# Transformer block: pooling and windowed-attention mixing, then a squared-ReLU MLP

A Trainium2 kernel in Tile, and a series of changes to it. Each change is traced through the code, then its result is given.

The kernel normalises 1024 rows in row tiles of 128, mixes them by pooling windows and windowed attention, projects back, and runs a squared-ReLU MLP with a final norm. Most fp32 products are three TensorE matmuls on a high and a low part: ScalarE copies the high part and VectorE, or in places GpSimd, subtracts to get the low part, and the tail keeps such subtractions waiting in `lows`. The MLP's first product is built from seven block products for each of 16 column pairs, accumulated in the eight banks of `psum2` and stored to `us` in DRAM, from which the second product reads. Much of the attention and early MLP work lives in `k4` and `kb`; `first.close()` gives that space back and `wr`, `sp_` and `u2` take it. Dependences between tiles order the engines, and from `tc.manual_schedule()` on each engine takes its instructions in the order in which the code writes them.

## The inputs

The reference program's inputs, by name, type and shape:

~~~text
x: float32 [1, 1024, 1024]
norm_mix_g: float32 [1, 1024]
w_in: float32 [1, 1024, 2048]
w_pool: float32 [1, 4, 128, 128]
pool_scale: float32 [1, 512]
rpb: float32 [1, 8, 15, 31]
w_out: float32 [1, 1024, 1024]
norm_mlp_g: float32 [1, 1024]
w_up: float32 [1, 1024, 4096]
w_down: float32 [1, 4096, 1024]
final_g: float32 [1024]
~~~

## The kernel

This version passes the check below. Parts that the changes do not touch are left out, as marked.

~~~python
from contextlib import ExitStack
import concourse.bass as bass
import concourse.tile as tile
from concourse import mybir
from concourse.masks import make_identity
from concourse._compat import with_exitstack
F32 = mybir.dt.float32
F32R = mybir.dt.float32r
AF = mybir.ActivationFunctionType
ALU = mybir.AluOpType
PSUM = bass.MemoryType.PSUM
DRAM = bass.MemoryType.DRAM
P = 128
T = 1024
D = 1024
DFF = 4096
NC8 = 8
HALF = 512
WINDOWS = (2, 4, 8, 16)
GW = 64
EPS = 1e-6
BIG = 1e30
BANDS = ((0, 24, 0), (8, 32, 1), (24, 32, 1), (40, 24, 2))
WIDTHS = (24, 32, 24)
WOFF = (0, 24, 56)
WSUM = 80
KR = 12
NPAIR = 16
NARROW, WIDE = 13, 3
EARLY = 3
LOADS, CUTS, STAGGERED = 10, 4, 4
@with_exitstack
def block_kernel(ctx, tc, x, norm_mix_g, w_in, w_pool, pool_scale, rpb, w_out,
                 norm_mlp_g, w_up, w_down, final_g, out):
    nc = tc.nc
    x = x[0]
    w_in = w_in[0]
    w_pool = w_pool[0]
    rpb = rpb[0]
    w_out = w_out[0]
    w_up = w_up[0]
    w_down = w_down[0]
    out = out[0]
    pad0 = ctx.enter_context(tc.tile_pool(name="pad0", bufs=1))
    pad0.tile([P, 88], F32, name="padding0")
    const = ctx.enter_context(tc.tile_pool(name="const", bufs=1))
    dram = ctx.enter_context(tc.tile_pool(name="dram", bufs=1, space=DRAM))
    banks = [tc.tile_pool(name="psum", bufs=2, space=PSUM), tc.tile_pool(name="psum2", bufs=8, space=PSUM)]
    firstp = ExitStack()
    psum = [firstp.enter_context(banks[0])]
    small = ctx.enter_context(tc.tile_pool(name="small", bufs=4))
    pad1 = ctx.enter_context(tc.tile_pool(name="pad1", bufs=1))
    pad1.tile([P, 80], F32, name="padding1")
    ka = ctx.enter_context(tc.tile_pool(name="ka", bufs=2, side="right", reuse_waits="tile"))
    k2 = ctx.enter_context(tc.tile_pool(name="k2", bufs=5, side="right"))
    first = ExitStack()
    kb = first.enter_context(tc.tile_pool(name="kb", bufs=2, side="right"))
    k4 = first.enter_context(tc.tile_pool(name="k4", bufs=1, side="right"))
    def bank(tag):
        return psum[0].tile([P, 512], F32, tag=tag, name=f"ps_{tag}")
    def t2(name, dt=F32):
        return k2.tile([P, 512], dt, tag="k2", name=name)
    def t4(name, dt=F32):
        return k4.tile([P, 1024], dt, tag="k4", name=name, bufs=NARROW)
    def t4w(name, n=1040):
        return k4.tile([P, 1152], F32, tag="k4w", name=name, bufs=WIDE)[:, :n]
    def t16(pool, name):
        return pool.tile([P, 4096], F32R, tag="k16", name=name)
    def r32(ap):
        return ap.bitcast(F32)
    ident = const.tile([P, P], F32, name="ident")
    make_identity(nc, ident)
    mhalf = const.tile([P, 1], F32, name="mhalf")
    nc.gpsimd.memset(mhalf, -0.5)
    psc = const.tile([P, 4], F32, name="psc")
    ef = const.tile([P, 4, 16], F32, name="ef")
    for g, w in enumerate(WINDOWS):
        for t in range(w // 2):
            nc.gpsimd.memset(ef[:, g, t:t + 1], w / (t + w // 2))
        for i in range(w // 2 - 1):
            nc.gpsimd.memset(ef[:, g, 8 + i:9 + i], w / (w - 1 - i))
    def split(hi, lo, src, lo_eng=None):
        nc.scalar.copy(out=hi, in_=src)
        (lo_eng or nc.vector).tensor_tensor(out=lo, in0=src, in1=r32(hi), op=ALU.subtract)
    def rstd(ssq):
        ms = small.tile([P, 1], F32, tag="ms", name="ms")
        if len(ssq) == 2:
            nc.gpsimd.tensor_scalar(out=ms, in0=ssq[0], scalar1=ssq[1], scalar2=EPS,
                                    op0=ALU.add, op1=ALU.add)
        else:
            nc.gpsimd.tensor_scalar(out=ms, in0=ssq[0], scalar1=EPS, scalar2=None, op0=ALU.add)
        rs = small.tile([P, 1], F32, tag="rs", name="rs")
        nc.gpsimd.tensor_tensor(out=rs, in0=ms, in1=mhalf, op=ALU.pow)
        return rs
    def sumsq(src, scratch):
        ssq = small.tile([P, 1], F32, tag="ssq", name="ssq")
        nc.scalar.activation(out=scratch, in_=src, func=AF.Square, scale=D ** -0.5, accum_out=ssq)
        return ssq
    def normed(src, gs, hn):
        n = D // len(gs)
        cuts = [slice(k * n, (k + 1) * n) for k in range(len(gs))]
        rs = rstd([sumsq(src[:, c], hn[:, c]) for c in cuts])
        for c, g in zip(cuts, gs):
            nc.vector.scalar_tensor_tensor(out=hn[:, c], in0=src[:, c], scalar=rs, in1=g,
                                           op0=ALU.mult, op1=ALU.mult)
    def transposed(hn, hi, lo, t0, tags):
        for g in range(2):
            pt = bank(tags[g])
            for k in range(4):
                c = 4 * g + k
                nc.tensor.transpose(pt[:, k * P:(k + 1) * P], hn[:, c * P:(c + 1) * P], ident)
            split(hi[g][:, :, t0:t0 + P], lo[g][:, :, t0:t0 + P],
                  pt.rearrange("p (k t) -> p k t", k=4))
    def three(ps, wh, wl, ah, al, first, last, more=False):
        nc.tensor.matmul(ps, wh, ah, start=first, stop=False, skip_group_check=more)
        yield
        nc.tensor.matmul(ps, wh, al, start=False, stop=False, skip_group_check=more)
        yield
        nc.tensor.matmul(ps, wl, ah, start=False, stop=last, skip_group_check=more)
        yield
    later = []
    def step(k):
        if later and k % 4 == 0:
            later.pop(0)()
    def flush():
        while later:
            later.pop(0)()
    def run(steps):
        for k, _ in enumerate(steps):
            step(k)
    def quads(ts):
        return [t.rearrange("p (c t) -> p c t", c=4) for t in ts]
    vd = dram.tile([T, HALF], F32, name="vd")
    ad = dram.tile([T, D], F32, name="ad")
    di = dram.tile([8, 5, 16, KR, WSUM], F32, name="di")
    df = dram.tile([8, 8, 16, 8, WSUM], F32, name="df")
    x2 = dram.tile([T, D], F32, name="x2")
    us = [dram.tile([NPAIR, P, HALF], F32, name=f"us{i}") for i in range(7)]
    def pieces(hi, lo, src, n, eng=None):
        w = src.shape[1] // n
        for k in range(n):
            sl = slice(k * w, (k + 1) * w)
            later.append(lambda sl=sl: split(hi[:, sl], lo[:, sl], src[:, sl], lo_eng=eng))
    def fetch(col):
        raw = t4("wraw").rearrange("p (c n) -> p c n", c=NC8)
        nc.sync.dma_start(out=raw, in_=w_in[:, col:col + P].rearrange("(c p) n -> p c n", p=P))
        wh = t4("wh", F32R).rearrange("p (c n) -> p c n", c=NC8)
        wl = t4("wl", F32R).rearrange("p (c n) -> p c n", c=NC8)
        return wh, wl, raw
    hh, hl = zip(*[quads([t16(k, "hh"), t16(k, "hl")]) for k in (ka, kb)])
    with ExitStack() as pv:
        vp = pv.enter_context(tc.tile_pool(name="vp", bufs=1))
        hp_ = pv.enter_context(tc.tile_pool(name="hn", bufs=2))
        wvh = vp.tile([P, NC8, HALF], F32R, name="wvh")
        wvl = vp.tile([P, NC8, HALF], F32R, name="wvl")
        gb = vp.tile([P, D], F32, name="gb")
        ones = vp.tile([1, P], F32, name="ones")
        grow = vp.tile([1, D], F32, name="grow")
        xts, raws = [], []
        def load_x(tt, parts=1):
            xt = t4("xt")
            n = D // parts
            for k in range(parts):
                nc.sync.dma_start(out=xt[:, k * n:(k + 1) * n],
                                  in_=x[tt * P:(tt + 1) * P, k * n:(k + 1) * n])
            xts.append(xt)
        tb = pv.enter_context(tc.tile_pool(name="tb", bufs=1))
        p0 = tb.tile([8, 15, 72], F32, name="p0")
        strip = tb.tile([P, 15, 32], F32, name="strip")
        nc.gpsimd.memset(ones, 1.0)
        nc.vector.memset(p0, 0.0)
        nc.scalar.dma_start(out=grow, in_=norm_mix_g)
        load_x(0, 2)
        for i in range(4):
            raw = (t4w("wvraw", 1024) if i < WIDE else t4("wvraw")).rearrange("p (c n) -> p c n", c=2)
            nc.sync.dma_start(out=raw, in_=w_in[2 * i * P:2 * (i + 1) * P, 1536:2048]
                              .rearrange("(c p) n -> p c n", p=P))
            raws.append(raw)
            if i == 1:
                load_x(1)
        nc.sync.dma_start(out=p0[:, :, 32:63], in_=rpb)
        with nc.allow_non_contiguous_dma(reason="512 scales"):
            nc.sync.dma_start(out=psc, in_=pool_scale.rearrange("o (g p) -> p (o g)", p=P))
# ... lines 184 to 188 left out
        def norm_x(tt):
            hn = hp_.tile([P, D], F32, tag="hn", name="hn")
            normed(xts[tt], gps if tt == 0 else [gb], hn)
            return hn
        def project_v(tt):
            tsl = slice(tt * P, (tt + 1) * P)
            ps = bank("pp")
            for c in range(NC8):
                g, k = divmod(c, 4)
                run(three(ps, hh[g][:, k, tsl], hl[g][:, k, tsl], wvh[:, c, :], wvl[:, c, :],
                          c == 0, c == NC8 - 1))
            vs = t2("vs")
            nc.scalar.copy(out=vs, in_=ps)
            nc.sync.dma_start(out=vd[tsl, :], in_=vs)
        transposed(norm_x(0), hh, hl, 0, ("S", "T"))
        for nh, ps in enumerate(gps):
            nc.scalar.copy(out=gb[:, nh * HALF:(nh + 1) * HALF], in_=ps)
        nc.vector.tensor_scalar(out=p0, in0=p0, scalar1=-1.0, scalar2=None, op0=ALU.mult)
        for b in range(16):
            nc.sync.dma_start(out=strip[8 * b:8 * b + 8], in_=p0[:, :, 39 - b:71 - b])
        for c in range(NC8):
            split(wvh[:, c, :], wvl[:, c, :], raws[c // 2][:, c % 2, :])
        tf = tb.tile([P, 15, WSUM], F32, name="tf")
        ti = tb.tile([P, 16, WSUM], F32, name="ti")
# ... lines 213 to 218 left out
                def keep(lo, hi, cm, cs, base):
                    nc.gpsimd.affine_select(
                        out=tf[:, :, o + lo:o + hi], in_=tf[:, :, o + lo:o + hi],
                        pattern=[[0, 15], [cs, hi - lo]], base=base + cs * lo,
                        channel_multiplier=cm, compare_op=ALU.is_ge, fill=BIG)
# ... lines 224 to 233 left out
        def store_tables():
            for s in range(4, 9):
                nc.sync.dma_start(out=di[:, s - 4].rearrange("h b r c -> b h (r c)"),
                                  in_=ti[:, 8 - s:8 - s + KR, :])
            for a in (0, 1, 2, 3, 5, 6, 7):
                nc.sync.dma_start(out=df[:, a].rearrange("h b r c -> b h (r c)"),
                                  in_=tf[:, 7 - a:15 - a, :])
# ... lines 241 to 248 left out
        def loaded():
            flush()
            w = weights.pop(0)
            if weights:
                pieces(*weights[0], 2, nc.gpsimd)
            if cols:
                weights.append(fetch(cols.pop(0)))
            return w
# ... lines 257 to 283 left out
    def pool_group(g, loaded):
# ... lines 285 to 293 left out
        wg = k2.tile([P, 512], F32, tag="k2", name="wr")[:, :P]
        nc.sync.dma_start(out=wg, in_=w_pool[g])
        wgs = k2.tile([P, 512], F32R, tag="k2", name="wgs")
        plh, pll = [], []
        sums = [u, t4w("ps0")]
        def first():
            nc.vector.tensor_tensor(out=sums[1][:, 1:1040], in0=u[:, 0:1039], in1=u[:, 1:1040], op=ALU.add)
        def double(k, lo, hi):
            s, d = sums[-1], t4w("ps1")
            nc.vector.tensor_tensor(out=d[:, lo:hi], in0=s[:, lo - k:hi - k], in1=s[:, lo + k:hi + k], op=ALU.add)
            sums.append(d)
        def mean():
            s = sums[-1]
            nl, nr = w // 2, w // 2 - 1
            nc.vector.tensor_tensor(out=s[:, 8:8 + nl], in0=s[:, 8:8 + nl], in1=ef[:, g, 0:nl], op=ALU.mult)
            if nr:
                nc.vector.tensor_tensor(out=s[:, 1032 - nr:1032], in0=s[:, 1032 - nr:1032],
                                        in1=ef[:, g, 8:8 + nr], op=ALU.mult)
            nc.vector.scalar_tensor_tensor(out=u[:, 8:1032], in0=s[:, 8:1032], scalar=1.0 / w,
                                           in1=u[:, 8:1032], op0=ALU.mult, op1=ALU.subtract)
        def weights_split():
            split(wgs[:, :P], wgs[:, P:2 * P], wg)
        def parts(k):
            if k == 0:
                plh.append(t4("plh", F32R))
                pll.append(t4("pll", F32R))
            sl = slice(k * HALF, (k + 1) * HALF)
            split(plh[0][:, sl], pll[0][:, sl], u[:, 8 + k * HALF:8 + (k + 1) * HALF])
# ... lines 322 to 327 left out
        later.extend(chain + [mean, weights_split, lambda: parts(0), lambda: parts(1)])
        def last():
            mixed[g] = t4("mx")
            for th in range(2):
                sl = slice(th * HALF, (th + 1) * HALF)
                ps = bank("pp")
                yield from three(ps, wgs[:, :P], wgs[:, P:2 * P], plh[0][:, sl], pll[0][:, sl], True, True)
                nc.scalar.activation(out=mixed[g][:, sl], in_=ps, func=AF.Copy, scale=psc[:, g:g + 1])
        return last
    with ExitStack() as pt_:
        bp = pt_.enter_context(tc.tile_pool(name="bp", bufs=1))
        qk = pt_.enter_context(tc.tile_pool(name="qk", bufs=12))
        sp = pt_.enter_context(tc.tile_pool(name="sp", bufs=4))
        bias = {}
        for e in range(2):
            for rb in range(2):
                bt = bp.tile([P, KR, WSUM], F32, name=f"bias{e}{rb}")
                nc.gpsimd.memset(bt, BIG)
                bias[e, rb] = bt
        def load_bias(h, e, rb):
            bt = bias[e, rb]
            if rb == 0:
                nc.sync.dma_start(out=bt[64:128], in_=di[h, 0:4].rearrange("s b r c -> (s b) r c"))
                nc.sync.dma_start(out=bt[0:64, 0:8, :], in_=df[h, 0:4].rearrange("s b r c -> (s b) r c"))
            else:
                nc.sync.dma_start(out=bt[0:80], in_=di[h].rearrange("s b r c -> (s b) r c"))
                nc.sync.dma_start(out=bt[80:128, 4:12, :], in_=df[h, 5:8].rearrange("s b r c -> (s b) r c"))
        def load_v(hp, j):
            c0, w, _ = BANDS[j]
            raw = t2("vraw").rearrange("p (c n) -> p c n", c=4)
            for c in range(4):
                src = bass.AP(vd.tensor, vd.offset + (c * 4 * GW + c0) * HALF + hp * P,
                              [[GW * HALF, 4], [HALF, w], [1, P]])
                nc.sync.dma_start(out=raw[:4 * w, c, :], in_=src)
            return raw
        def split_v(raw, j):
            w = BANDS[j][1]
            vhl = t4("vhl", F32R).rearrange("p (c s d) -> p c s d", c=4, s=4)
            split(vhl[:4 * w, :, 0:4:3, :], vhl[:4 * w, :, 1:3, :],
                  raw[:4 * w].rearrange("p c (e d) -> p c e d", e=2), lo_eng=nc.gpsimd)
            return vhl
        def tq(name):
            return qk.tile([P, T], F32R, tag="qk", name=name)
        def side(e):
            return slice(64 * e, 64 * e + 64), slice(64 - 64 * e, 128 - 64 * e)
        ready = {}
        def project_qk(hp, loaded, last_first=False):
# ... lines 375 to 406 left out
            else:
                for th in range(2):
                    ps = bank("pp")
                    yield from project(wgt, [(th, ps)])
                    evac(th, ps)
        tiles = [(hp, j, e, rb) for hp in range(4) for j in range(4) for e in range(2) for rb in range(2)]
        bs, vraw, vhls, state = [], {}, {}, {}
        def scores(i):
            hp, j, e, rb = tiles[i]
            q1, k1, kl = ready[hp]
            c0, w, jt = BANDS[j]
            n = KR * w
            ks = (slice(4 * rb, 4 * rb + KR), slice(c0, c0 + w))
            qt = q1[e][:, (2 * j + rb) * P:(2 * j + rb + 1) * P]
            ps = bank("S")
# ... lines 422 to 425 left out
            s = sp.tile([P, 384], F32, tag="s", name="s")
            mn = small.tile([P, 1], F32, tag="mn", name="mn")
            nc.vector.tensor_tensor_reduce(
                out=s[:, :n].rearrange("p (r c) -> p r c", c=w),
                in0=ps[:, :n].rearrange("p (r c) -> p r c", c=w),
                in1=bias[e, rb][:, :, WOFF[jt]:WOFF[jt] + w],
                scale=1.0, scalar=3e38, op0=ALU.add, op1=ALU.min, accum_out=mn)
            if j == 3 and hp < 3:
                load_bias(2 * hp + 2 + e, e, rb)
            return s, mn
        def softmax(i, s, mn):
            n = KR * BANDS[tiles[i][1]][1]
            sm = small.tile([P, 1], F32, tag="sm", name="sm")
            nc.scalar.activation(out=s[:, :n], in_=s[:, :n], func=AF.Exp,
                                 bias=mn, scale=-1.0, accum_out=sm)
            ri = small.tile([P, 1], F32, tag="ri", name="ri")
            nc.vector.reciprocal(out=ri, in_=sm)
            nc.gpsimd.tensor_scalar(out=s[:, :n], in0=s[:, :n], scalar1=ri,
                                    scalar2=1.0, op0=ALU.mult, op1=ALU.mult)
        def turned(i, s):
            w = BANDS[tiles[i][1]][1]
            pt = bank("T")
            for c in range(3):
                nc.tensor.transpose(pt[:4 * w, c * P:(c + 1) * P], s[:, c * 4 * w:(c + 1) * 4 * w], ident)
            pth = sp.tile([P, 3, 2, P], F32R, tag="pth", name="pth", bufs=2)
            split(pth[:4 * w, :, 0, :], pth[:4 * w, :, 1, :],
                  pt[:4 * w, :3 * P].rearrange("p (c q) -> p c q", c=3))
            return pth
        def values(i, pth):
            hp, j, e, rb = tiles[i]
            w = BANDS[j][1]
            if rb == 0:
                state["po"] = bank("O")
            po = state["po"]
            for c in range(3):
                nc.tensor.matmul(po[:, 256 * rb:256 * rb + 256],
                                 vhls[hp, j][:4 * w, c + rb, 2 * e:2 * e + 2, :],
                                 pth[:4 * w, c, :, :], start=(c == 0), stop=(c == 2))
            return po
        def gathered(i, po):
            hp, j, e, rb = tiles[i]
            if rb == 0:
                return
            me, ot = side(e)
            pov = po.rearrange("p (r l q) -> p r l q", r=2, l=2)
            o1 = sp.tile([P, 2, P], F32, tag="o1", name="o1", bufs=2)
# ... lines 472 to 477 left out
        def wo_half(i):
            wos[i] = t16(ka, "woh"), t16(ka, "wol")
            for c in range(4):
                wo_chunk(i, c)
        def wo_chunk(i, c):
            raw = t4("woraw")
            nc.sync.dma_start(out=raw, in_=w_out[i * HALF + c * P:i * HALF + (c + 1) * P, :])
            cs = slice(c * D, (c + 1) * D)
            pieces(wos[i][0][:, cs], wos[i][1][:, cs], raw, 2, nc.gpsimd if c % 2 else None)
        def out_half(ms, wo, tt, nh, ps):
            tl = slice((tt % 4) * P, (tt % 4 + 1) * P)
            for c in range(4):
                sl = slice(c * D + nh * HALF, c * D + (nh + 1) * HALF)
                yield from three(ps, ms[c][:, 0, tl], ms[c][:, 1, tl], wo[0][:, sl], wo[1][:, sl],
                                 c == 0, c == 3)
        def m_split(src, th, t):
            m = t.rearrange("p (l t) -> p l t", l=2)
            split(m[:, 0, :], m[:, 1, :], src[:, th * HALF:(th + 1) * HALF])
            return m
        def m_attn(h, th, t):
            mb[th].append(m_split(bs[h], th, t))
# ... lines 499 to 523 left out
        def filler():
            finish = None
            for o in order[1:]:
# ... lines 527 to 530 left out
                if finish:
                    for _ in range(40):
                        next(steps)
                        yield
                    flush()
                    yield from finish()
                    finish = None
                if o == "q3":
                    later.extend(lambda g=g: ma[0].append(m_split(mixed[g], 0, t4("msp", F32R))) for g in range(4))
                    for _ in range(32):
                        next(steps)
                        yield
                    flush()
                    wo_half(0)
                finish = yield from steps
            flush()
            yield from out_pools()
# ... lines 548 to 556 left out
        def pump(upto):
            while state["done"] < upto:
                k = next(fill, None)
                if k is None:
                    return
                state["done"] += 1
                step(k[0])
        soft, turn = {}, {}
        for i in range(len(tiles) + 3):
            if i < len(tiles):
                hp, j, e, rb = tiles[i]
                if (j, e, rb) == (0, 0, 0):
                    bs.append(t4("bt"))
                soft[i], mn = scores(i)
            if i - 2 in soft:
                turn[i - 2] = turned(i - 2, soft.pop(i - 2))
            if i < len(tiles):
                softmax(i, soft[i], mn)
                if i % 4 == 1:
                    v = i // 4 + 1
                    if v < 16:
                        vhls[divmod(v, 4)] = split_v(vraw[divmod(v, 4)], v % 4)
                    if v + 1 < 16:
                        vraw[divmod(v + 1, 4)] = load_v(*divmod(v + 1, 4))
            at = 11 * i if i < 46 else 506 + (i - 46) * 8.4
            pump(at + 5)
            po = values(i - 3, turn.pop(i - 3)) if i - 3 in turn else None
            pump(at + 11)
            if po is not None:
                gathered(i - 3, po)
        for _, k in fill:
            step(0)
        flush()
        m_attn(3, 0, t4("msp", F32R))
    hb = ctx.enter_context(tc.tile_pool(name="hb", bufs=5, reuse_waits="tile"))
    def t_op(pool):
        return pool.tile([P, 2, 4, HALF], F32R, tag="h" if pool is hb else "k16", name="hop")
    ops = {i: t_op(hb) for i in (1, 5, 2, 3, 4)}
    ops.update({i: t_op(ka) for i in (6, 7)})
    def load_early(b):
        raw = t4("uraw").rearrange("p (c n) -> p c n", c=NC8)
        nc.sync.dma_start(out=raw, in_=w_up[:, 2 * b * P:(2 * b + 1) * P]
                          .rearrange("(c p) n -> p c n", p=P))
        return raw
    firstp.close()
    psum[0] = ctx.enter_context(banks[1])
    ctx.enter_context(tc.manual_schedule())
    def bank(name):
        return psum[0].tile([P, 512], F32, tag="b", name=f"ps_{name}")
    lows = []
    def low(key, lo, src, hi):
        lows.append((key, lambda: nc.vector.tensor_tensor(out=lo, in0=src, in1=r32(hi), op=ALU.subtract)))
    def due(*keys):
        while any(k in keys for k, _ in lows):
            lows.pop(0)[1]()
    def vec(out, in0, in1, op):
        nc.vector.tensor_tensor(out=out, in0=in0, in1=in1, op=op)
        if lows:
            lows.pop(0)[1]()
    def cut2(key, hi, lo, src):
        nc.scalar.copy(out=hi, in_=src)
        low(key, lo, src, hi)
    def split_early(raw, b):
        out = []
        for k in range(2):
            s = t4("us", F32R).rearrange("p (l c n) -> p l c n", l=2, c=4)
            cut2(("us", b, k), s[:, 0], s[:, 1], raw[:, 4 * k:4 * k + 4, :])
            out.append(s)
        return out
    def product(ps, s, t, more=False):
        for c in range(4):
            run(three(ps, s[:, 0, c], s[:, 1, c], t[:, 0, c], t[:, 1, c], c == 0 and not more, c == 3, more))
    def op_split(i, tsl, src):
        cut2(("op", i), ops[i][:, 0, :, tsl], ops[i][:, 1, :, tsl], src)
    halves = {}
    def raws_of(t0):
        if t0 not in halves:
            if t0 == 3:
                bb = [t2("b"), t2("b")]
            else:
                t = t4("both")
                bb = [t[:, :HALF], t[:, HALF:]]
            halves[t0] = [x.rearrange("p (k t) -> p k t", k=4) for x in bb]
        return halves[t0]
    def turn(hn):
        pts = []
        for g in range(2):
            pt = bank("t")
            for k in range(4):
                c = 4 * g + k
                nc.tensor.transpose(pt[:, k * P:(k + 1) * P], hn[:, c * P:(c + 1) * P], ident)
            pts.append(pt.rearrange("p (k t) -> p k t", k=4))
        return pts
    def operands(pts, tt):
        th, t0 = divmod(tt, 4)
        tsl = slice(t0 * P, (t0 + 1) * P)
        b11, b21 = raws_of(t0)
        if th == 0:
            def first_half():
                for i, b, pv in zip((1, 2), (b11, b21), pts):
                    nc.scalar.copy(out=b, in_=pv)
                    op_split(i, tsl, b)
            return [first_half]
        t1, t2_, b22 = [t2("t").rearrange("p (k t) -> p k t", k=4) for _ in range(3)]
        def sub(i, d, x, y):
            vec(d, x, y, ALU.subtract)
            op_split(i, tsl, d)
        def start():
            nc.scalar.copy(out=b22, in_=pts[1])
            sub(5, t1, pts[0], b11)
        def last():
            due(("op", 7))
            sub(4, b21, t2_, b21)
            op_split(3, tsl, b22)
        return [start, lambda: sub(6, t2_, pts[1], t1), lambda: sub(7, b11, t2_, b11), last]
    acc = state["acc"]
    def load_acc(tt):
        if tt < NC8:
            a = acc[tt] = t4w("acc", D)
            nc.sync.dma_start(out=a, in_=ad[tt * P:(tt + 1) * P, :])
    load_acc(1)
    gb2 = t4w("gb2", D)
    nc.sync.dma_start(out=gb2, in_=norm_mlp_g[0].partition_broadcast(P))
    px, pe, pw, pz = {}, {}, {}, {}
    r11, r12, r21, r22 = {}, {}, {}, {}
    raw_early, early, hns, turned_ = {}, {}, {}, {}
    rest = []
    def out_tile(tt):
        while rest:
            rest.pop(0)()
        a = acc[tt]
        for nh in range(2):
            nsl = slice(nh * HALF, (nh + 1) * HALF)
            ps = bank("o")
            run(out_half(mb[tt // 4], wos[1], tt, nh, ps))
            vec(a[:, nsl], ps, a[:, nsl], ALU.add)
        nc.sync.dma_start(out=x2[tt * P:(tt + 1) * P, :], in_=a)
        load_acc(tt + 2)
        hns[tt] = t4("hn2")
        rs = rstd([sumsq(a, hns[tt])])
        if tt < 4:
            m = t4("msp", F32R).rearrange("p (l t) -> p l t", l=2)
            cut2(("mb1", tt), m[:, 0], m[:, 1], bs[tt][:, HALF:])
            mb[1].append(m)
        rest.append(lambda: nc.vector.scalar_tensor_tensor(out=hns[tt], in0=a, scalar=rs, in1=gb2,
                                                           op0=ALU.mult, op1=ALU.mult))
    def halfway(tt):
        steps = operands(turn(hns.pop(tt)), tt)
        steps[:] = steps[:2] + rest + steps[2:]
        rest.clear()
        for s in steps:
            s()
    def relu_square(r):
        nc.scalar.activation(out=r, in_=r, func=AF.Relu)
        nc.scalar.activation(out=r, in_=r, func=AF.Square)
    def early_pair(b):
        due(("us", b, 0), ("us", b, 1), ("op", 1), ("op", 2))
        px[b], pe[b] = bank("x"), bank("e")
        product(px[b], early[b][0], ops[1])
        product(pe[b], early[b][1], ops[2])
    def early_done(b):
        t = t4("r11")
        r, m = t[:, :HALF], t[:, HALF:]
        nc.scalar.copy(out=m, in_=px[b])
        vec(r, pe[b], m, ALU.add)
        relu_square(r)
        nc.sync.dma_start(out=us[0][b], in_=r)
    for tt in range(4):
        out_tile(tt)
        if tt:
            halfway(tt - 1)
    raw_early[0] = load_early(0)
    due(*[("mb1", k) for k in range(4)])
    out_tile(4)
    halfway(3)
    raw_early[1] = load_early(1)
    early[0] = split_early(raw_early[0], 0)
    out_tile(5)
    halfway(4)
    early_pair(0)
    out_tile(6)
    early_done(0)
    raw_early[2] = load_early(2)
    early[1] = split_early(raw_early[1], 1)
    halfway(5)
    out_tile(7)
    halfway(6)
    early_pair(1)
    while rest:
        rest.pop(0)()
    early[2] = split_early(raw_early[2], 2)
    pts7 = turn(hns.pop(7))
    early_done(1)
    early_pair(2)
    last_steps = operands(pts7, 7)
    last_steps.pop(0)()
    early_done(2)
    first.close()
    wr = ctx.enter_context(tc.tile_pool(name="wr", bufs=3, side="right", reuse_waits="tile"))
    sp_ = ctx.enter_context(tc.tile_pool(name="sp_", bufs=10, side="right", reuse_waits="tile"))
    u2 = ctx.enter_context(tc.tile_pool(name="u2", bufs=15, side="right", reuse_waits="tile"))
    raws, temps = {}, {}
    def load_up(b):
        raws[b] = wr.tile([P, NC8, 2 * P], F32, tag="raw", name="wraw")
        nc.sync.dma_start(out=raws[b], in_=w_up[:, 2 * b * P:2 * (b + 1) * P]
                          .rearrange("(c p) n -> p c n", p=P))
# ... lines 763 to 765 left out
    def cut(b, i):
        raw = raws[b]
        a11, a12 = raw[:, 0:4, 0:P], raw[:, 4:8, 0:P]
        a21, a22 = raw[:, 0:4, P:2 * P], raw[:, 4:8, P:2 * P]
        src = {1: a11, 2: a12, 3: a12, 4: a22, 7: a21}.get(i)
        if i == 5:
            src = temps[b] = sp_.tile([P, 4, P], F32, tag="t", name="t", bufs=2)
            vec(src, a21, a22, ALU.add)
        elif i == 6:
            src = temps[b]
            due((b, 5))
            vec(src, src, a11, ALU.subtract)
        elif i == 7:
            vec(src, a11, src, ALU.subtract)
        elif i == 3:
            due((b, 2))
            vec(src, src, temps.pop(b), ALU.subtract)
        s = cuts[b, i] = sp_.tile([P, 2, 4, P], F32R, tag="s", name="s")
        cut2((b, i), s[:, 0], s[:, 1], src)
        left_cuts[b] = left_cuts.get(b, 7 if b >= EARLY else 5) - 1
        if left_cuts[b] == 0 and b + 3 < NPAIR:
            due((b, i))
            load_up(b + 3)
    m1, m5, m16, m167 = {}, {}, {}, {}
    def tu(name):
        return u2.tile([P, HALF], F32, tag="u", name=name)
    def stored(i, b, src):
        nc.sync.dma_start(out=us[i - 1][b], in_=src)
    def relu2(x, y, op=ALU.add):
        r = tu("r")
        vec(r, x, y, op)
        relu_square(r)
        return r
# ... lines 799 to 801 left out
        def one(i, x, y, op):
            def go():
                z = r12[b] if i == 7 else tu("s")
                sums[i] = z
                vec(z, x(), y(), op)
                stored(i, b, z)
            lazy.append(go)
# ... lines 809 to 812 left out
    def multiply(b, i):
        due((b, i), ("op", i))
        s = cuts.pop((b, i))
        if i == 1:
            px[b] = bank("x")
            product(px[b], s, ops[1])
        elif i == 2:
            pe[b] = bank("e")
            product(pe[b], s, ops[2])
        elif i == 5:
            pw[b] = bank("w")
            product(pw[b], s, ops[5])
        elif i == 4:
            pz[b] = bank("z")
            product(pz[b], s, ops[4])
        else:
            product(pw[b] if i == 3 else px[b], s, ops[i], True)
    def copied(ps, name):
        c = tu(name)
        nc.scalar.copy(out=c, in_=ps)
        return c
    def evacuate(b, i):
        if i == 1:
            m1[b] = copied(px[b], "m1")
        elif i == 5:
            m5[b] = copied(pw[b], "m5")
        elif i == 6:
            m16[b] = copied(px[b], "m16")
        elif i == 2:
            r11[b] = relu2(pe[b], m1[b])
            stored(1, b, r11[b])
        elif i == 7:
            m167[b] = copied(px[b], "m167")
            r22[b] = relu2(px[b], m5[b])
            stored(4, b, r22[b])
        elif i == 3:
            r12[b] = relu2(pw[b], m16[b])
            if b < EARLY:
                r11[b] = tu("r11")
                nc.sync.dma_start(out=r11[b], in_=us[0][b])
        else:
            r21[b] = relu2(m167[b], pz[b], ALU.subtract)
            stored(2, b, r21[b])
            u_sums(b)
    wd = w_down.rearrange("(b k p) (j n) -> k j p b n", k=2, p=P, j=2)
    def quarter(*homes):
        ts = [None, None]
        def part(b, n=1):
            k = b // 8
            if ts[k] is None:
                pool = homes[k]
                ts[k] = pool.tile([P, 8, HALF], F32, tag="h" if pool is hb else "k16", name="pq")
            return ts[k][:, b % 8:b % 8 + n, :]
        return part
    def kept(name):
        last = sp_.tile([P, HALF], F32, tag="t", name=name, bufs=2) if name == "m167" else tu(name)
        return [tu(name) for _ in range(3)] + [last]
    qp, qq, qr = quarter(hb, hb), quarter(ka, hb), quarter(ka, hb)
    plan = {
        1: ((0, 0, qp), qp, None, None),
        5: ((0, 1, qq), qp, (qp, qq, qp), None),
        6: ((1, 1, qr), qp, (qp, qr, qp), None),
        3: (None, qr, None, (qq, qr, qq)),
        7: (None, qq, None, None),
        2: ((1, 0, qr), qr, None, (qp, qp, qr)),
        4: (None, qp, None, None),
    }
    order_d = [(i, b) for i in plan for b in range(NPAIR)]
    loaded_u, cut_d = {}, {}
    def load_d(i, b):
        if b % 2:
            return
        if b % 4 == 0:
            loaded_u[i, b // 4] = wr.tile([P, 4, HALF], F32, tag="raw", name="ur")
        u = loaded_u[i, b // 4][:, b % 4:b % 4 + 2]
        if plan[i][0]:
            k, j, dst = plan[i][0]
            nc.sync.dma_start(out=dst(b, 2), in_=wd[k, j][:, b:b + 2, :])
        nc.sync.dma_start(out=u, in_=us[i - 1][b:b + 2].rearrange("b p n -> p b n"))
    def cut_pair(i, b):
        _, right, total, ahead = plan[i]
# ... lines 894 to 898 left out
        for src in (u[:, b % 4:b % 4 + 1, :], right(b)):
            t = sp_.tile([P, 2, HALF], F32R, tag="s", name="st")
            split(t[:, 0:1], t[:, 1:2], src)
            out.append(t)
        cut_d[i, b] = out
        if ahead:
            dst, x, y = ahead
            nc.vector.tensor_tensor(out=dst(b), in0=x(b), in1=y(b), op=ALU.subtract)
    seq = [(0, 5), (0, 6), (1, 5), (1, 6), (0, 7), (0, 3), (0, 4), (2, 5), (2, 6), (1, 7), (1, 3), (1, 4),
           (2, 7), (2, 3), (2, 4)]
    seq += [(b, i) for b in range(EARLY, NPAIR) for i in (1, 5, 6, 2, 7, 3, 4)]
    queue = list(seq)
    for k in range(2):
        cut(*queue.pop(0))
        last_steps.pop(0)()
    cut(*queue.pop(0))
    last_steps.pop(0)()
    loads, splits = order_d[:LOADS], order_d[:CUTS]
    for n, x in enumerate(seq):
        while queue and seq.index(queue[0]) <= n + 5:
            cut(*queue.pop(0))
        multiply(*x)
        if n >= 1:
            evacuate(*seq[n - 1])
        if lazy and x[1] != 7:
            lazy.pop(0)()
        left = len(seq) - 1 - n
        if left <= 5:
            for _ in range(2):
                if loads:
                    load_d(*loads.pop(0))
        if left <= 2:
            cut_pair(*splits.pop(0))
    evacuate(*seq[-1])
    while lazy:
        lazy.pop(0)()
    while lows:
        lows.pop(0)[1]()
    def four(s, t, tt, ps, first, last, more):
        tl = slice(tt * P, (tt + 1) * P)
        run(three(ps[tt], s[:, 0, tl], s[:, 1, tl], t[:, 0], t[:, 1], first and not more, last, more))
    def residual(c, th, j):
        for tt in range(4):
            x = t2("x2t")
            row = (4 * th + tt) * P
            nc.sync.dma_start(out=x, in_=x2[row:row + P, j * HALF:(j + 1) * HALF])
            nc.gpsimd.tensor_tensor(out=c[tt], in0=c[tt], in1=x, op=ALU.add)
    def save(ps, name):
        out = kept(name)
        for tt in range(4):
            nc.scalar.copy(out=out[tt], in_=ps[tt])
        return out
    def added(c, ps):
        for tt in range(4):
            nc.vector.tensor_tensor(out=c[tt], in0=ps[tt], in1=c[tt], op=ALU.add)
# ... lines 954 to 966 left out
    def prepared(tt):
        scr = t2("scr")
        q = const.tile([P, 1], F32, name=f"q{tt}")
        nc.scalar.activation(out=scr, in_=c[5][tt], func=AF.Square, scale=D ** -0.5, accum_out=q)
        nc.gpsimd.tensor_scalar(out=q, in0=q, scalar1=EPS, scalar2=None, op0=ALU.add)
        ssq22.append(q)
        nc.vector.tensor_tensor(out=c[5][tt], in0=c[5][tt], in1=gf[0][:, HALF:], op=ALU.mult)
    def after(i, b):
        if b == NPAIR - 1:
            if i == 1:
                c[1] = save(pa, "m1")
            elif i == 5:
                c[5] = save(pb, "m5")
            elif i == 6:
                c[16] = save(pa, "m16")
            elif i == 3:
                added(c[16], pb)
            elif i == 7:
                c[167] = save(pa, "m167")
                added(c[5], pa)
            elif i == 2:
                added(c[1], pb)
        elif b == 2:
            if i == 5:
                residual(c[1], 0, 0)
            elif i == 6:
                residual(c[5], 1, 1)
            elif i == 3:
                residual(c[16], 0, 1)
                misc = hb.tile([P, 4, D], F32, tag="h", name="misc")
                gf.append(misc[:, 0])
                ys.extend([misc[:, 1], misc[:, 2]])
                nc.sync.dma_start(out=gf[0], in_=final_g.partition_broadcast(P))
            elif i == 2:
                residual(c[167], 1, 0)
        if i == 2 and b in (5, 7, 9, 11):
            prepared((b - 5) // 2)
        if i == 4 and 1 <= b <= 8:
            if b % 2:
                ends.append(finished(b // 2))
            next(ends[-1])
    for x in splits:
        cut_pair(*x)
    for n, (i, b) in enumerate(order_d):
        if n + LOADS < len(order_d):
            load_d(*order_d[n + LOADS])
        if n + CUTS < len(order_d):
            cut_pair(*order_d[n + CUTS])
        if b == 0:
            if i in (1, 4):
                pa = [bank("a") for _ in range(4)]
            elif i in (5, 2):
                pb = [bank("b") for _ in range(4)]
        ps = pa if i in (1, 6, 7, 4) else pb
        more = i in (6, 3, 7)
        if i == 4 and b >= NPAIR - STAGGERED:
            held[b] = cut_d.pop((i, b))
            continue
        s, t = cut_d.pop((i, b))
        for tt in range(4):
            four(s, t, tt, ps, b == 0, b == NPAIR - 1, more)
        after(i, b)
    for tt in range(4):
        for b, (s, t) in held.items():
            four(s, t, tt, pa, False, b == NPAIR - 1, False)
        z = c[167][tt]
        nc.vector.tensor_tensor(out=z, in0=z, in1=pa[tt], op=ALU.subtract)
        y = ys[tt % 2]
        ssq = sumsq(z, y[:, :HALF])
        ms = small.tile([P, 1], F32, tag="ms", name="ms")
        nc.vector.tensor_tensor(out=ms, in0=ssq, in1=ssq22[tt], op=ALU.add)
        rs = small.tile([P, 1], F32, tag="rs", name="rs")
        nc.gpsimd.tensor_tensor(out=rs, in0=ms, in1=mhalf, op=ALU.pow)
        nc.vector.tensor_tensor(out=z, in0=z, in1=gf[0][:, :HALF], op=ALU.mult)
        rows = slice((4 + tt) * P, (5 + tt) * P)
        nc.scalar.mul(out=y[:, HALF:], in_=c[5][tt], mul=rs)
        nc.scalar.dma_start(out=out[rows, HALF:], in_=y[:, HALF:])
        nc.vector.tensor_scalar(out=y[:, :HALF], in0=z, scalar1=rs, scalar2=None, op0=ALU.mult)
        nc.sync.dma_start(out=out[rows, :HALF], in_=y[:, :HALF])
_INS = ['x', 'norm_mix_g', 'w_in', 'w_pool', 'pool_scale', 'rpb', 'w_out',
        'norm_mlp_g', 'w_up', 'w_down', 'final_g']
_OUTS = [((1, 1024, 1024), 'float32')]
def kernel(**inputs):
    import numpy as _np
    import concourse.bacc as _bacc
# ... lines 1052 to 1056 left out
    for name in _INS:
        a = _np.ascontiguousarray(inputs[name])
        arrays[f"in_{name}_dram"] = a
        args.append(nc.dram_tensor(f"in_{name}_dram", a.shape, _mybir.dt.from_np(a.dtype), kind="ExternalInput").ap())
    for i, (shape, dtype) in enumerate(_OUTS):
        dt = _mybir.dt.from_np(_np.dtype(dtype))
        args.append(nc.dram_tensor(f"out_{i}_dram", shape, dt, kind="ExternalOutput").ap())
# ... lines 1064 to 1068 left out
~~~

## The check

Each version is built for the chip and then run in the instruction-level simulator with its race detector on. The run must end, and the outputs must be finite and agree with the reference within bounds. A version can fail by a data race (a PSUM bank conflict among them), a semaphore race, a deadlock, NaN or inf, wrong values, a read of memory that it has not written, or a refusal by the build. The simulator fills memory that was never written with NaN and refuses most reads of bytes that still belong to an earlier tile. Tile gives a tile its slot at its first write; tiles of one tag take their slots in the order in which the code first writes them, while other ready work may be reordered; a deadlock over slots is found when the kernel is built.

## Change 1, to the kernel above

~~~diff
--- before.py
+++ after.py
@@ -27,7 +27,7 @@
 KR = 12
 NPAIR = 16
 NARROW, WIDE = 13, 3
-EARLY = 3
+EARLY = 4
 LOADS, CUTS, STAGGERED = 10, 4, 4
 @with_exitstack
 def block_kernel(ctx, tc, x, norm_mix_g, w_in, w_pool, pool_scale, rpb, w_out,
@@ -593,11 +593,12 @@
         return pool.tile([P, 2, 4, HALF], F32R, tag="h" if pool is hb else "k16", name="hop")
     ops = {i: t_op(hb) for i in (1, 5, 2, 3, 4)}
     ops.update({i: t_op(ka) for i in (6, 7)})
+    raw_early, early = {}, {}
     def load_early(b):
         raw = t4("uraw").rearrange("p (c n) -> p c n", c=NC8)
         nc.sync.dma_start(out=raw, in_=w_up[:, 2 * b * P:(2 * b + 1) * P]
                           .rearrange("(c p) n -> p c n", p=P))
-        return raw
+        raw_early[b] = raw
     firstp.close()
     psum[0] = ctx.enter_context(banks[1])
     ctx.enter_context(tc.manual_schedule())
@@ -616,13 +617,13 @@
     def cut2(key, hi, lo, src):
         nc.scalar.copy(out=hi, in_=src)
         low(key, lo, src, hi)
-    def split_early(raw, b):
-        out = []
+    def split_early(b):
+        raw, out = raw_early[b], []
         for k in range(2):
             s = t4("us", F32R).rearrange("p (l c n) -> p l c n", l=2, c=4)
             cut2(("us", b, k), s[:, 0], s[:, 1], raw[:, 4 * k:4 * k + 4, :])
             out.append(s)
-        return out
+        early[b] = out
     def product(ps, s, t, more=False):
         for c in range(4):
             run(three(ps, s[:, 0, c], s[:, 1, c], t[:, 0, c], t[:, 1, c], c == 0 and not more, c == 3, more))
@@ -679,8 +680,7 @@
     nc.sync.dma_start(out=gb2, in_=norm_mlp_g[0].partition_broadcast(P))
     px, pe, pw, pz = {}, {}, {}, {}
     r11, r12, r21, r22 = {}, {}, {}, {}
-    raw_early, early, hns, turned_ = {}, {}, {}, {}
-    rest = []
+    hns, rest = {}, []
     def out_tile(tt):
         while rest:
             rest.pop(0)()
@@ -694,15 +694,15 @@
         load_acc(tt + 2)
         hns[tt] = t4("hn2")
         rs = rstd([sumsq(a, hns[tt])])
-        if tt < 4:
-            m = t4("msp", F32R).rearrange("p (l t) -> p l t", l=2)
-            cut2(("mb1", tt), m[:, 0], m[:, 1], bs[tt][:, HALF:])
-            mb[1].append(m)
         rest.append(lambda: nc.vector.scalar_tensor_tensor(out=hns[tt], in0=a, scalar=rs, in1=gb2,
                                                            op0=ALU.mult, op1=ALU.mult))
-    def halfway(tt):
+    def m_second(h):
+        m = t4("msp", F32R).rearrange("p (l t) -> p l t", l=2)
+        cut2(("mb1", h), m[:, 0], m[:, 1], bs[h][:, HALF:])
+        mb[1].append(m)
+    def halfway(tt, other=None):
         steps = operands(turn(hns.pop(tt)), tt)
-        steps[:] = steps[:2] + rest + steps[2:]
+        steps[:] = steps[:2] + rest + ([other] if other else []) + steps[2:]
         rest.clear()
         for s in steps:
             s()
@@ -720,37 +720,39 @@
         nc.scalar.copy(out=m, in_=px[b])
         vec(r, pe[b], m, ALU.add)
         relu_square(r)
-        nc.sync.dma_start(out=us[0][b], in_=r)
+        nc.scalar.dma_start(out=us[0][b], in_=r)
+    m_second(0)
+    m_second(1)
     for tt in range(4):
+        if tt == 3:
+            load_early(0)
         out_tile(tt)
+        if tt < 2:
+            m_second(tt + 2)
         if tt:
             halfway(tt - 1)
-    raw_early[0] = load_early(0)
     due(*[("mb1", k) for k in range(4)])
     out_tile(4)
+    split_early(0)
     halfway(3)
-    raw_early[1] = load_early(1)
-    early[0] = split_early(raw_early[0], 0)
-    out_tile(5)
-    halfway(4)
-    early_pair(0)
-    out_tile(6)
-    early_done(0)
-    raw_early[2] = load_early(2)
-    early[1] = split_early(raw_early[1], 1)
-    halfway(5)
-    out_tile(7)
-    halfway(6)
-    early_pair(1)
+    load_early(1)
+    due(("us", 0, 0), ("us", 0, 1))
+    last = EARLY - 1
+    for b in range(last):
+        out_tile(5 + b)
+        def other():
+            if b:
+                early_done(b - 1)
+            split_early(b + 1)
+        halfway(4 + b, other)
+        early_pair(b)
+        due(("us", b + 1, 0), ("us", b + 1, 1))
+        if b + 2 < EARLY:
+            load_early(b + 2)
     while rest:
         rest.pop(0)()
-    early[2] = split_early(raw_early[2], 2)
-    pts7 = turn(hns.pop(7))
-    early_done(1)
-    early_pair(2)
-    last_steps = operands(pts7, 7)
-    last_steps.pop(0)()
-    early_done(2)
+    last_steps = operands(turn(hns.pop(7)), 7)
+    early_pair(last)
     first.close()
     wr = ctx.enter_context(tc.tile_pool(name="wr", bufs=3, side="right", reuse_waits="tile"))
     sp_ = ctx.enter_context(tc.tile_pool(name="sp_", bufs=10, side="right", reuse_waits="tile"))
@@ -847,7 +849,7 @@
             stored(4, b, r22[b])
         elif i == 3:
             r12[b] = relu2(pw[b], m16[b])
-            if b < EARLY:
+            if b < EARLY - 2:
                 r11[b] = tu("r11")
                 nc.sync.dma_start(out=r11[b], in_=us[0][b])
         else:
@@ -905,14 +907,18 @@
             dst, x, y = ahead
             nc.vector.tensor_tensor(out=dst(b), in0=x(b), in1=y(b), op=ALU.subtract)
     seq = [(0, 5), (0, 6), (1, 5), (1, 6), (0, 7), (0, 3), (0, 4), (2, 5), (2, 6), (1, 7), (1, 3), (1, 4),
-           (2, 7), (2, 3), (2, 4)]
+           (3, 5), (3, 6), (2, 7), (2, 3), (2, 4), (3, 7), (3, 3), (3, 4)]
     seq += [(b, i) for b in range(EARLY, NPAIR) for i in (1, 5, 6, 2, 7, 3, 4)]
     queue = list(seq)
-    for k in range(2):
+    cut(*queue.pop(0))
+    last_steps.pop(0)()
+    last_steps.pop(0)()
+    for b in (last - 1, last):
+        m1[b] = copied(px[b], "m1")
+        r11[b] = relu2(pe[b], m1[b])
+        stored(1, b, r11[b])
         cut(*queue.pop(0))
         last_steps.pop(0)()
-    cut(*queue.pop(0))
-    last_steps.pop(0)()
     loads, splits = order_d[:LOADS], order_d[:CUTS]
     for n, x in enumerate(seq):
         while queue and seq.index(queue[0]) <= n + 5:
~~~

The change raises `EARLY` to four, reorders the early column pairs around `out_tile` and `halfway`, and evacuates the last two pairs after `first.close()`. Two things are to be checked: whether every subtraction still waiting in `lows` when `first.close()` runs reads only tiles outside `k4`, and whether the eight `psum2` banks suffice while `px` and `pe` of the last two pairs wait.

`halfway(6, other)` is the last call before the close that adds to `lows`. Its step `last` runs `due(("op", 7))`, which empties the list, and then appends `("op", 4)` and `("op", 3)`. `early_pair(2)`, the `due` after it and `early_pair(3)` ask for other keys and pop nothing. Two entries reach `first.close()`. The second reads `b22`, from `k2`. The first reads `b21`, which for `t0 == 2` is `t[:, HALF:]` of `t4("both")`, a `k4` tile.

After the close `cut(0, 5)` issues `vec(src, a21, a22, ALU.add)`, and only then does `vec` pop `("op", 4)`. The add fills an `sp_` tile, in the space that replaces `k4`, so it waits until `both` is given up. `both` waits for the subtraction. The subtraction stands behind the add on VectorE, whose queue is strict FIFO (the Trainium skill, "PSUM — Partial Sum Buffer"). Neither can start.

The banks are not at fault: `px` of four pairs, `pe` of two and the two of `turn` make eight of eight, and the evacuations need no further bank.

Verdict: it deadlocks.

Result: the version deadlocked.

~~~text
DeadlockException: Deadlock detected!
  line 1070, in kernel: with _tile.TileContext(nc, schedule_with_timeline_sim=True) as tc:
~~~

## Change 2, to the kernel above

~~~diff
--- before.py
+++ after.py
@@ -27,7 +27,7 @@
 KR = 12
 NPAIR = 16
 NARROW, WIDE = 13, 3
-EARLY = 3
+EARLY = 4
 LOADS, CUTS, STAGGERED = 10, 4, 4
 @with_exitstack
 def block_kernel(ctx, tc, x, norm_mix_g, w_in, w_pool, pool_scale, rpb, w_out,
@@ -593,11 +593,12 @@
         return pool.tile([P, 2, 4, HALF], F32R, tag="h" if pool is hb else "k16", name="hop")
     ops = {i: t_op(hb) for i in (1, 5, 2, 3, 4)}
     ops.update({i: t_op(ka) for i in (6, 7)})
+    raw_early, early = {}, {}
     def load_early(b):
         raw = t4("uraw").rearrange("p (c n) -> p c n", c=NC8)
         nc.sync.dma_start(out=raw, in_=w_up[:, 2 * b * P:(2 * b + 1) * P]
                           .rearrange("(c p) n -> p c n", p=P))
-        return raw
+        raw_early[b] = raw
     firstp.close()
     psum[0] = ctx.enter_context(banks[1])
     ctx.enter_context(tc.manual_schedule())
@@ -616,13 +617,13 @@
     def cut2(key, hi, lo, src):
         nc.scalar.copy(out=hi, in_=src)
         low(key, lo, src, hi)
-    def split_early(raw, b):
-        out = []
+    def split_early(b):
+        raw, out = raw_early[b], []
         for k in range(2):
             s = t4("us", F32R).rearrange("p (l c n) -> p l c n", l=2, c=4)
             cut2(("us", b, k), s[:, 0], s[:, 1], raw[:, 4 * k:4 * k + 4, :])
             out.append(s)
-        return out
+        early[b] = out
     def product(ps, s, t, more=False):
         for c in range(4):
             run(three(ps, s[:, 0, c], s[:, 1, c], t[:, 0, c], t[:, 1, c], c == 0 and not more, c == 3, more))
@@ -679,8 +680,7 @@
     nc.sync.dma_start(out=gb2, in_=norm_mlp_g[0].partition_broadcast(P))
     px, pe, pw, pz = {}, {}, {}, {}
     r11, r12, r21, r22 = {}, {}, {}, {}
-    raw_early, early, hns, turned_ = {}, {}, {}, {}
-    rest = []
+    hns, rest = {}, []
     def out_tile(tt):
         while rest:
             rest.pop(0)()
@@ -694,15 +694,15 @@
         load_acc(tt + 2)
         hns[tt] = t4("hn2")
         rs = rstd([sumsq(a, hns[tt])])
-        if tt < 4:
-            m = t4("msp", F32R).rearrange("p (l t) -> p l t", l=2)
-            cut2(("mb1", tt), m[:, 0], m[:, 1], bs[tt][:, HALF:])
-            mb[1].append(m)
         rest.append(lambda: nc.vector.scalar_tensor_tensor(out=hns[tt], in0=a, scalar=rs, in1=gb2,
                                                            op0=ALU.mult, op1=ALU.mult))
-    def halfway(tt):
+    def m_second(h):
+        m = t4("msp", F32R).rearrange("p (l t) -> p l t", l=2)
+        cut2(("mb1", h), m[:, 0], m[:, 1], bs[h][:, HALF:])
+        mb[1].append(m)
+    def halfway(tt, other=None):
         steps = operands(turn(hns.pop(tt)), tt)
-        steps[:] = steps[:2] + rest + steps[2:]
+        steps[:] = steps[:2] + rest + ([other] if other else []) + steps[2:]
         rest.clear()
         for s in steps:
             s()
@@ -720,37 +720,41 @@
         nc.scalar.copy(out=m, in_=px[b])
         vec(r, pe[b], m, ALU.add)
         relu_square(r)
-        nc.sync.dma_start(out=us[0][b], in_=r)
+        nc.scalar.dma_start(out=us[0][b], in_=r)
+    m_second(0)
+    m_second(1)
     for tt in range(4):
+        if tt == 3:
+            load_early(0)
         out_tile(tt)
+        if tt < 2:
+            m_second(tt + 2)
         if tt:
             halfway(tt - 1)
-    raw_early[0] = load_early(0)
     due(*[("mb1", k) for k in range(4)])
     out_tile(4)
+    split_early(0)
     halfway(3)
-    raw_early[1] = load_early(1)
-    early[0] = split_early(raw_early[0], 0)
-    out_tile(5)
-    halfway(4)
-    early_pair(0)
-    out_tile(6)
-    early_done(0)
-    raw_early[2] = load_early(2)
-    early[1] = split_early(raw_early[1], 1)
-    halfway(5)
-    out_tile(7)
-    halfway(6)
-    early_pair(1)
+    load_early(1)
+    due(("us", 0, 0), ("us", 0, 1))
+    last = EARLY - 1
+    for b in range(last):
+        out_tile(5 + b)
+        def other():
+            if b:
+                early_done(b - 1)
+            split_early(b + 1)
+        halfway(4 + b, other)
+        early_pair(b)
+        due(("us", b + 1, 0), ("us", b + 1, 1))
+        if b + 2 < EARLY:
+            load_early(b + 2)
     while rest:
         rest.pop(0)()
-    early[2] = split_early(raw_early[2], 2)
-    pts7 = turn(hns.pop(7))
-    early_done(1)
-    early_pair(2)
-    last_steps = operands(pts7, 7)
-    last_steps.pop(0)()
-    early_done(2)
+    last_steps = operands(turn(hns.pop(7)), 7)
+    early_pair(last)
+    while lows:
+        lows.pop(0)[1]()
     first.close()
     wr = ctx.enter_context(tc.tile_pool(name="wr", bufs=3, side="right", reuse_waits="tile"))
     sp_ = ctx.enter_context(tc.tile_pool(name="sp_", bufs=10, side="right", reuse_waits="tile"))
@@ -847,7 +851,7 @@
             stored(4, b, r22[b])
         elif i == 3:
             r12[b] = relu2(pw[b], m16[b])
-            if b < EARLY:
+            if b < EARLY - 2:
                 r11[b] = tu("r11")
                 nc.sync.dma_start(out=r11[b], in_=us[0][b])
         else:
@@ -905,14 +909,18 @@
             dst, x, y = ahead
             nc.vector.tensor_tensor(out=dst(b), in0=x(b), in1=y(b), op=ALU.subtract)
     seq = [(0, 5), (0, 6), (1, 5), (1, 6), (0, 7), (0, 3), (0, 4), (2, 5), (2, 6), (1, 7), (1, 3), (1, 4),
-           (2, 7), (2, 3), (2, 4)]
+           (3, 5), (3, 6), (2, 7), (2, 3), (2, 4), (3, 7), (3, 3), (3, 4)]
     seq += [(b, i) for b in range(EARLY, NPAIR) for i in (1, 5, 6, 2, 7, 3, 4)]
     queue = list(seq)
-    for k in range(2):
+    cut(*queue.pop(0))
+    last_steps.pop(0)()
+    last_steps.pop(0)()
+    for b in (last - 1, last):
+        m1[b] = copied(px[b], "m1")
+        r11[b] = relu2(pe[b], m1[b])
+        stored(1, b, r11[b])
         cut(*queue.pop(0))
         last_steps.pop(0)()
-    cut(*queue.pop(0))
-    last_steps.pop(0)()
     loads, splits = order_d[:LOADS], order_d[:CUTS]
     for n, x in enumerate(seq):
         while queue and seq.index(queue[0]) <= n + 5:
~~~

The change raises `EARLY` to four, reorders the early pairs, drains `lows` before `first.close()`, and evacuates the last two pairs into `u2` afterwards. Two things are to be checked: whether `last_steps` and all other work issued after `first.close()` read no `k4` tile, and whether the `NARROW` slots of `k4` suffice with `load_early(0)` placed before `out_tile(3)`.

`operands(turn(hns.pop(7)), 7)` issues only transposes before the close; its four steps run afterwards. They read two `psum2` banks, `halves[3]` and three `t` tiles, all five of these from `k2` (`halves[3]` because `t0 == 3`), and write `ops` in `hb` and `ka`. Two subtractions stood in `lows`: `("op", 4)` reads `b21` of a `both` tile, `("op", 3)` reads `b22` in `k2`. The loop `while lows:` issues both before the close. The later evacuations go from PSUM to `u2`, and the cuts from `wr` to `sp_`. No `k4` tile is touched after the close.

Before `out_tile(3)`, counting all of `mb[0]` in `k4`, there are four `mb[0]`, four `mb[1]`, two `both`, one `hn2` and the new `uraw`: 12. The `bs` tiles are gone, since `out_tile(2)` popped the last `mb1` subtraction. `out_tile(3)` adds its `hn2`: 13, which is `NARROW`, and ends `mb[0]`.

At `split_early(1)` four `mb[1]`, three `both`, two old and two new `us`, `uraw` and `hn2` make 13. A turn later one `both` has gone and one `r11` has come: 13 again.

Verdict: it passes the check.

Result: the version passed the check.

## Change 3, on top of change 2

~~~diff
--- before.py
+++ after.py
@@ -737,24 +737,21 @@
     halfway(3)
     load_early(1)
     due(("us", 0, 0), ("us", 0, 1))
-    last = EARLY - 1
-    for b in range(last):
+    for b in range(EARLY - 1):
         out_tile(5 + b)
-        def other():
-            if b:
-                early_done(b - 1)
-            split_early(b + 1)
-        halfway(4 + b, other)
+        halfway(4 + b, lambda: split_early(b + 1))
         early_pair(b)
         due(("us", b + 1, 0), ("us", b + 1, 1))
         if b + 2 < EARLY:
             load_early(b + 2)
+        early_done(b)
+    last = EARLY - 1
     while rest:
         rest.pop(0)()
+    due(("us", last, 0), ("us", last, 1))
     last_steps = operands(turn(hns.pop(7)), 7)
     early_pair(last)
-    while lows:
-        lows.pop(0)[1]()
+    last_steps.pop(0)()
     first.close()
     wr = ctx.enter_context(tc.tile_pool(name="wr", bufs=3, side="right", reuse_waits="tile"))
     sp_ = ctx.enter_context(tc.tile_pool(name="sp_", bufs=10, side="right", reuse_waits="tile"))
@@ -851,7 +848,7 @@
             stored(4, b, r22[b])
         elif i == 3:
             r12[b] = relu2(pw[b], m16[b])
-            if b < EARLY - 2:
+            if b < EARLY - 1:
                 r11[b] = tu("r11")
                 nc.sync.dma_start(out=r11[b], in_=us[0][b])
         else:
@@ -912,15 +909,13 @@
            (3, 5), (3, 6), (2, 7), (2, 3), (2, 4), (3, 7), (3, 3), (3, 4)]
     seq += [(b, i) for b in range(EARLY, NPAIR) for i in (1, 5, 6, 2, 7, 3, 4)]
     queue = list(seq)
-    cut(*queue.pop(0))
-    last_steps.pop(0)()
-    last_steps.pop(0)()
-    for b in (last - 1, last):
-        m1[b] = copied(px[b], "m1")
-        r11[b] = relu2(pe[b], m1[b])
-        stored(1, b, r11[b])
+    for k in range(3):
         cut(*queue.pop(0))
         last_steps.pop(0)()
+        if k == 1:
+            m1[last] = copied(px[last], "m1")
+            r11[last] = relu2(pe[last], m1[last])
+            stored(1, last, r11[last])
     loads, splits = order_d[:LOADS], order_d[:CUTS]
     for n, x in enumerate(seq):
         while queue and seq.index(queue[0]) <= n + 5:
~~~

The change calls `early_done(b)` within its own loop turn, evacuates only the last early pair after `first.close()`, and replaces the drain of `lows` with one `last_steps` step. Two things are to be checked: whether each `r11[b]` is stored once and reloaded exactly where `b < EARLY - 1` requires, and whether no `lows` entry left at `first.close()` reads a `k4` tile.

The loop calls `early_done(b)` once each for `b` 0, 1 and 2, and each call stores `us[0][b]`. Pair 3 is stored by `stored(1, last, r11[last])` after the close, and pairs from `EARLY` on by `evacuate(b, 2)`. So every block of `us[0]` is written once. On the chip `early_done` keeps its result only in a local `k4` tile, and `evacuate(b, 3)` reloads `r11[b]` for `b < EARLY - 1`, which is exactly 0, 1 and 2; `r11[3]` already sits in `u2`. The reload reads the DRAM tile that the store wrote, so it waits for that store's completion.

In the last turn `halfway(6, ...)` leaves two entries in `lows`: `("op", 4)`, which reads `b21` of a `both` tile in `k4`, and `("op", 3)`, which reads `b22` in `k2`. The `vec` in `early_done(2)` pops the first. `last_steps.pop(0)()` then runs `start`: its `vec` pops the second, and `op_split` appends `("op", 5)`, whose source is `t1` in `k2`. That single entry crosses `first.close()`. Of the three steps left, the first uses `t` tiles and a bank, and the other two also use `halves[3]`, which is in `k2` as well.

Verdict: it passes the check.

Result: the version passed the check.

## Change 4, on top of change 2

~~~diff
--- before.py
+++ after.py
@@ -45,7 +45,7 @@
     pad0.tile([P, 88], F32, name="padding0")
     const = ctx.enter_context(tc.tile_pool(name="const", bufs=1))
     dram = ctx.enter_context(tc.tile_pool(name="dram", bufs=1, space=DRAM))
-    banks = [tc.tile_pool(name="psum", bufs=2, space=PSUM), tc.tile_pool(name="psum2", bufs=8, space=PSUM)]
+    banks = [tc.tile_pool(name="psum", bufs=2, space=PSUM), tc.tile_pool(name="psum2", bufs=8, space=PSUM, reuse_waits="tile")]
     firstp = ExitStack()
     psum = [firstp.enter_context(banks[0])]
     small = ctx.enter_context(tc.tile_pool(name="small", bufs=4))
@@ -912,21 +912,23 @@
            (3, 5), (3, 6), (2, 7), (2, 3), (2, 4), (3, 7), (3, 3), (3, 4)]
     seq += [(b, i) for b in range(EARLY, NPAIR) for i in (1, 5, 6, 2, 7, 3, 4)]
     queue = list(seq)
-    cut(*queue.pop(0))
-    last_steps.pop(0)()
-    last_steps.pop(0)()
-    for b in (last - 1, last):
-        m1[b] = copied(px[b], "m1")
-        r11[b] = relu2(pe[b], m1[b])
-        stored(1, b, r11[b])
+    for k in range(3):
         cut(*queue.pop(0))
         last_steps.pop(0)()
+    last_steps.pop(0)()
     loads, splits = order_d[:LOADS], order_d[:CUTS]
     for n, x in enumerate(seq):
-        while queue and seq.index(queue[0]) <= n + 5:
+        urgent = n and seq[n - 1][1] in (1, 6)
+        if urgent:
+            evacuate(*seq[n - 1])
+        while queue and seq.index(queue[0]) <= n + (3 if n < 4 else 5):
             cut(*queue.pop(0))
         multiply(*x)
-        if n >= 1:
+        if n in (4, 6):
+            b = last - 3 + n // 2
+            m1[b] = copied(px[b], "m1")
+            evacuate(b, 2)
+        if n and not urgent:
             evacuate(*seq[n - 1])
         if lazy and x[1] != 7:
             lazy.pop(0)()
~~~

The change gives `psum2` `reuse_waits="tile"`, moves the evacuation of the last two early pairs into the `seq` loop, and alters when cuts and evacuations are issued. Two things are to be checked: whether eight banks suffice while `px` and `pe` of those pairs stay unevacuated, and whether each `px[b]` is copied to `m1[b]` before the product for `(b, 6)` accumulates onto it.

At the close all eight banks are taken: `px` of pairs 0 to 3, `pe` of pairs 2 and 3, and two from `turn`. The first two `last_steps` read those two for the last time, so the `seq` loop starts with six. `(0, 5)` takes the seventh at `n` 0 and `(1, 5)` the eighth at `n` 2; `(0, 6)`, `(1, 6)` and `(0, 7)` accumulate on banks already held. At `n` 4 `evacuate(2, 2)` ends `pe[2]`, and at `n` 5 `evacuate(0, 7)` ends `px[0]`, leaving six. `(0, 4)` at `n` 6 makes seven, then `pe[3]` and `pw[0]` end. Eight suffice.

`b = last - 3 + n // 2` is 2 at `n` 4 and 3 at `n` 6. The copies of `px[2]` and `px[3]` thus precede `(2, 6)` at `n` 8 and `(3, 6)` at `n` 13. `early_done` copied pairs 0 and 1, and from pair 4 on the `urgent` branch evacuates `(b, 1)` before `(b, 5)` is multiplied. The Trainium skill, "PSUM — Partial Sum Buffer", allows such a synchronised read of a partial sum.

Verdict: it passes the check.

Result: the version passed the check.
